# A change to a kernel

A Trainium2 kernel in Tile. Each change is traced through the code before it is run; then its result is given, and at the end why.

## The inputs

From the reference program:

~~~python
D_MODEL = 2048
BATCH = 1
SEQ = 512
DEPTH = 1
HEAD_DIM = 64
RWKV_WIDTH = 3 * D_MODEL // 8
POOL_WIDTH = D_MODEL // 4
SB_WIDTH = D_MODEL - RWKV_WIDTH - POOL_WIDTH
D_MIX = RWKV_WIDTH + POOL_WIDTH + SB_WIDTH
RWKV_HEADS = RWKV_WIDTH // HEAD_DIM
SB_HEADS = SB_WIDTH // HEAD_DIM
DECAY_RANK = 64
ICLR_RANK = 64
POOL_WINDOWS = (2, 4, 8, 16)
POOL_GROUPS = len(POOL_WINDOWS)
POOL_GROUP_WIDTH = POOL_WIDTH // POOL_GROUPS
SB_BLOCK = 128
RMS_EPS = 1e-6
GN_EPS = 64e-5
A_COLS = 4 * RWKV_WIDTH + DECAY_RANK + ICLR_RANK
B_COLS = 2 * POOL_WIDTH
C_COLS = 4 * SB_WIDTH
IN_COLS = A_COLS + B_COLS + C_COLS
_first_inputs = first_inputs
_narrow_inputs = first_inputs
DEPTH_2 = 2
CHUNK = 64
N_LEFT_CHUNKS = 8
BAND = (N_LEFT_CHUNKS + 1) * CHUNK
A_HEADS = 16
A_HEAD_DIM = 64
A_WIDTH = A_HEADS * A_HEAD_DIM
MAX_REL = 128
N_REL = 2 * MAX_REL + 1
S5_WIDTH = D_MODEL // 2
S5_GROUP = 16
S5_GROUPS = S5_WIDTH // S5_GROUP
S5_STATE = 64
DT_MIN = 0.001
DT_MAX = 0.1
EPS = 1e-6
def setup_inputs(seed=0):
    out = dict(first_inputs(seed))
    for name, value in second_inputs(seed + 1).items():
        if name != "x":
            out[name + "_2"] = value
    return out
def setup_inputs(seed=0):
    import zlib
    import numpy as np
    out = dict(_drawn_inputs(seed))
    spreads = {}
    factors = {'k_k': 7.946,
     'norm_even_g_2': 8.0,
     'w_in_even_2': 8.0,
     'rel_bias_2': 8.0,
     's5_lambda_re_2': 64.0,
     's5_lambda_im_2': 64.0,
     's5_log_dt_2': 64.0,
     's5_b_re_2': 64.0,
     's5_b_im_2': 64.0,
     's5_c_re_2': 64.0,
     's5_c_im_2': 64.0,
     's5_d_2': 8.0,
     'w_glu_2': 8.0,
     'b_glu_2': 30.462,
     'w_out_even_2': 8.0,
     'norm_odd_g_2': 8.0,
     'w_in_odd_2': 8.0,
     'b_forget_2': 8.0,
     'w_out_odd_2': 8.0}
    for name, (base, spread) in spreads.items():
        noise = np.random.default_rng([zlib.crc32(name.encode()), seed]).standard_normal(out[name].shape)
        drawn = base * np.exp(spread * noise) if base else spread * noise
        out[name] = __import__('jax').numpy.asarray(drawn.astype(out[name].dtype))
    for name, factor in factors.items():
        out[name] = (out[name] * factor).astype(out[name].dtype)
    return out
~~~

## The kernel

This version passes the check below. Parts that the changes do not touch are left out, as marked.

~~~python
import math
from contextlib import ExitStack
from collections import deque
from itertools import chain
import concourse.bass as bass
import concourse.tile as tile
from concourse import mybir
F32 = mybir.dt.float32
F32R = mybir.dt.float32r
I32 = mybir.dt.int32
BF16 = mybir.dt.bfloat16
AF = mybir.ActivationFunctionType
OP = mybir.AluOpType
PSUM = bass.MemoryType.PSUM
T = 512
KT = 16
QOFF = (512, 1024, 640, 0)
KOFF = (0, 512, 1024, 896)
BANK = ((0, 512), (512, 512), (1024, 256))
FIRST = (24,6,0)
POOL_AT = (5,5,11,11)
CHUNK = 4
RING = 4
SPLIT_AT = 1
# ... lines 25 to 31 stand in the diff
ODD_STEPS = ((4,20),16)
LAST_STEPS = ((4,16),14)
S5_STEPS = (0,10,6,16,0)
GRAM_WAIT = 2
FIRST_STEPS = 8
POOL_STEPS = 14
X_AFTER = (0,2,4,7)
NORM_AHEAD = 4
X_PRIORITY = 50
X_RING = 2
# ... lines 42 to 86 left out
def weights():
# ... lines 88 to 93 left out
    def out(name):
        first = [x for k in (0, 8) for c in (0, 1) for x in unit(name, c, k + 8, k)]
        if name == "w_out_odd_2":
            return first + units(name, *range(2, KT))
        return first + units(name, *range(2, KT - 2)) + [(name, c, k) for k in range(0, KT, CHUNK) for c in (KT - 2, KT - 1)]
# ... lines 99 to 116 left out
class Kern:
    def __init__(self, ctx, tc, A, out, dbg=None):
# ... lines 119 to 124 left out
        self.weights, self.loaded, self.parts = deque(self.plan), deque(), deque()
# ... lines 126 to 129 left out
        self.const = ctx.enter_context(tc.tile_pool(name="const", bufs=1))
        self.hl = ctx.enter_context(tc.tile_pool(name="hl", bufs=16))
        self.w = ctx.enter_context(tc.tile_pool(name="w", bufs=2))
        self.ps = ctx.enter_context(tc.tile_pool(name="ps", bufs=2, space=PSUM))
# ... lines 134 to 138 left out
    def add(self, out, a, b, eng=None):
# ... lines 140 to 142 left out
    def act(self, out, x, f, bias=None, scale=1.0):
        if bias is None:
            self.nc.scalar.activation(out, x, f, scale=scale)
        else:
            self.nc.scalar.activation(out, x, f, bias=bias, scale=scale)
    def copy(self, out, x, scale=1.0):
        self.nc.scalar.activation(out, x, AF.Copy, scale=scale)
    def split(self, hi, lo, x):
        self.copy(hi, x)
        self.sub(lo, x, hi.bitcast(F32))
# ... lines 153 to 155 left out
    def constants(self, tmp):
        nc, c = self.nc, self.const
        jp = tmp.tile([128, 128], I32, name="jp")
# ... lines 159 to 170 left out
        for h in (0, 1):
            r = slice(64 * h, 64 * h + 64)
            nc.vector.tensor_scalar(self.mk2[r, 0], jp[r, r], 0.0, None, op0=OP.is_ge)
            nc.vector.tensor_scalar(self.mk2[r, 1], jp[r, r], 0.0, -1.0 if h == 0 else 1.0, op0=OP.is_gt, op1=OP.mult)
        blk = tmp.tile([128, 128], F32, name="blk")
        nc.vector.memset(blk, 0.0)
        for h in (0, 1):
            nc.vector.memset(blk[64 * h:64 * h + 64, 64 * h:64 * h + 64], 1.0)
        mr = lambda name: c.tile([128, 128], F32R, name=name)
        self.blk_r = mr("blk_r")
        self.copy(self.blk_r, blk)
# ... lines 182 to 191 stand in the diff
        self.copy(self.ones_r, self.one.to_broadcast([128, 128]))
        self.suf_r = c.tile([128, 128], F32R, name="suf_r")
        nc.vector.tensor_scalar(self.suf_r, jp, 0.0, None, op0=OP.is_lt)
        self.omu = c.tile([128, 25], F32, name="omu")
        o, w = _PV["mu_a"]
        nc.vector.tensor_scalar(self.omu, self.pvt[:, o:o + w], -1.0, 1.0, op0=OP.mult, op1=OP.add)
        o, w = _PV["k_a"]
        self.oka = c.tile([128, 6], F32, name="oka")
        nc.vector.tensor_scalar(self.oka, self.pvt[:, o:o + w], -0.5, 1.0, op0=OP.mult, op1=OP.add)
# ... lines 201 to 214 left out
    def load_w(self, offset=200):
        if self.weights:
            name, c, k = at = self.weights.popleft()
            wr = self.w.tile([128, CHUNK, 128], F32, name="wr", bufs=RING)
            with self.tc.high_priority(offset=offset):
                self.nc.sync.dma_start(wr, self.A[name][c][:, k:k + CHUNK, :])
            self.loaded.append((at, wr))
    def split_w(self):
        if self.loaded:
# ... lines 224 to 231 left out
            else:
                self.split(wh, wl, wr)
            self.parts.append((at, wh, wl))
            self.load_w()
    def dense(self, name, c, acts, ps, k0=0, k1=None):
# ... lines 237 to 242 left out
        for k in range(k0, k1 or n):
# ... lines 244 to 246 left out
            if i == 0:
                if not self.parts:
                    self.split_w()
                w, wh, wl = self.parts.popleft()
                self.used += 1
                assert w == (name, c, k), (w, name, c, k)
            if i == SPLIT_AT:
                while len(self.parts) < self.lead and self.loaded:
                    self.split_w()
            hi, lo = acts[k]
            nc.tensor.matmul(ps, wh[:, i], hi, start=(k == 0), stop=False)
            nc.tensor.matmul(ps, wh[:, i], lo, start=False, stop=False)
            nc.tensor.matmul(ps, wl[:, i], hi, start=False, stop=(k == n - 1))
            yield
    def forget(self, w, acts, ps):
        for k, a in enumerate(acts):
            for i, x in enumerate(a):
                self.nc.tensor.matmul(ps[0:48], w[:, k], x, start=(k + i == 0), stop=(k == KT - 1 and i == 1))
            yield
    def dense_halves(self, name, units, acts, ps):
# ... lines 267 to 269 left out
        for s in (slice(0, T // 2), slice(T // 2, T)):
            for c, p in zip(units, ps):
                for k in range(n):
                    i = k % CHUNK
                    if not s.start:
                        if i == 0:
                            if not self.parts:
                                self.split_w()
                            w[c, k] = self.parts.popleft()[1:]
                        if i == SPLIT_AT:
                            while self.loaded and len(self.parts) < RING - 1:
                                self.split_w()
                    wh, wl = w[c, k - i]
                    hi, lo = acts[k]
                    nc.tensor.matmul(p[:, s], wh[:, i], hi[:, s], start=(k == 0), stop=False)
                    nc.tensor.matmul(p[:, s], wh[:, i], lo[:, s], start=False, stop=False)
                    nc.tensor.matmul(p[:, s], wl[:, i], hi[:, s], start=False, stop=(k == n - 1))
                    yield
    def pump(self, n):
        for _ in range(n):
# ... lines 290 to 294 left out
                next(self.extra, None)
    def big(self):
        return self.ps.tile([128, 512], F32, name="big", bufs=2)
    def early(self):
        return self.ps.tile([128, 512], F32, name="pa", bufs=2)
    def small(self):
        return self.ps.tile([128, 512], F32, name="sm", bufs=4)
    def ring(self, pool, name, bufs):
        return lambda dt=F32: pool.tile([128, T], dt, name=name, bufs=bufs)
# ... lines 304 to 335 stand in the diff
    def newton(self, m, y, t):
        V = self.nc.vector
        V.tensor_scalar(y, m.bitcast(I32), -0.5, 1597463007.0, op0=OP.mult, op1=OP.add)
        y = y.bitcast(F32)
        for _ in range(3):
            self.mul(t, y, y)
            V.scalar_tensor_tensor(t, t, -0.5, m, op0=OP.mult, op1=OP.mult)
            V.scalar_tensor_tensor(y, t, 1.5, y, op0=OP.add, op1=OP.mult)
        return y
    def sums(self, ps, hi, lo, mat):
        self.nc.tensor.matmul(ps, mat, hi, start=True, stop=False)
        self.nc.tensor.matmul(ps, mat, lo, start=False, stop=True)
        return ps
    def sumsq(self, pool, ssq, o, x, ring=None):
# ... lines 350 to 352 left out
        sq = ring() if ring else pool.tile([128, T], F32, name="sq", bufs=2)
        self.act(sq, x, AF.Square)
        if o < KT - 1:
            self.add(ssq, ssq, sq, eng=self.nc.gpsimd)
        return sq
    def out_operands(self, pool, yd):
        acts, tiles = [], []
        def load(k, n=KT - 1):
            while len(acts) < min(k + 1, n):
                while len(acts) + len(tiles) < min(k + 3, KT - 1):
                    tiles.append(pool.tile([128, T], F32, name="yl"))
                    self.nc.sync.dma_start(tiles[-1], yd[len(acts) + len(tiles) - 1])
                acts.append(self.operand(tiles.pop(0)))
# ... lines 366 to 369 left out
        ps = [self.big(), self.big()]
# ... lines 371 to 384 left out
    def out_last(self, x, name):
        for _ in self.stream:
            pass
        acts, ps, main = self.out_first
        acts.append(self.operand(x))
        finish(main)
        finish(self.dense(name, 1, acts, ps[1], 8))
    def make_acts(self, xs, gain=None):
        acts = []
        for k, x in enumerate(xs):
            acts.append(self.operand(x, None if gain is None else self.pv(gain, k)))
        return acts
    def operand(self, x, gain=None, eng=None, by=lambda t: t):
        hi = self.hl.tile([128, T], F32R, name="hi")
        lo = self.hl.tile([128, T], F32R, name="lo")
        if gain is None:
            self.split(by(hi), by(lo), x)
            return hi, lo
        if eng is None:
            self.copy(hi, x, scale=gain)
        else:
            eng.tensor_scalar(hi, x, gain, None, op0=OP.mult)
        self.nc.vector.scalar_tensor_tensor(lo, x, gain, hi.bitcast(F32), op0=OP.mult, op1=OP.subtract)
        return hi, lo
    def token_rs(self, pool, sums, n=4, lag=4):
        nc = self.nc
        V = nc.vector
        ps = self.early()
        for b in range(n):
            for i, s in enumerate(sums):
                nc.tensor.matmul(ps[:, b:b + 1], s[:, 128 * b:128 * b + 128], self.one, start=(i == 0),
                                 stop=(i == len(sums) - 1))
        small = lambda dt=F32: pool.tile([128, n], dt, name="nr", bufs=4)
        yield
        m = small()
        V.tensor_scalar(m, ps[:, 0:n], 1.0 / 2048, 1e-6, op0=OP.mult, op1=OP.add)
        y = self.newton(m, small(I32), small())
        for _ in range(lag):
            yield
        ps = self.early()
        for b in range(n):
            self.spread(ps[:, 128 * b:128 * b + 128], y[:, b:b + 1].to_broadcast([128, 128]))
        rs = self.const.tile([128, T], F32, name="rs", bufs=2)
        self.copy(rs[:, 0:128 * n], ps[:, 0:128 * n])
        return rs, ps
    def first(self, main, side, wait):
        out = []
        def steps():
            out.append((yield from side))
        finish(beside(main, steps(), wait))
        return out[0]
    def block1(self):
        nc, tc, A = self.nc, self.tc, self.A
        V = nc.vector
        self.pvt = self.const.tile([128, _nv], F32, name="pvt")
        yd = self.dram.tile([KT, 128, T], F32, name="y1")
        fr = ExitStack()
        self.fr = fr.enter_context(tc.tile_pool(name="fr", bufs=2))
        with tc.tile_pool(name="rk", bufs=1) as rp:
            acts = []
            tm = self.ring(rp, "tm", 9)
            xs = [self.fr.tile([128, 8, 3, 64], F32, name="RKV") for _ in range(2)]
            xs.append(rp.tile([128, 2, 8, 3, 64], F32, name="GT").rearrange("p a c x t -> p (a c) x t"))
            xs += [self.fr.tile([128, 8, 2, 64], F32, name="BK") for _ in range(2)]
# ... lines 449 to 451 left out
            ps = [self.small() for _ in FIRST]
# ... lines 453 to 459 left out
            def norm():
                sq = None
                for o in range(KT):
                    sq = self.sumsq(rp, ssq, o, xs[o], tm)
                    for _ in range(SQUARE_RATE):
                        yield
                self.add(ssq, ssq, sq)
                return (yield from self.token_rs(rp, [ssq], lag=RS_LAG_1))
            def main():
# ... lines 469 to 471 left out
                for i in range(n * KT):
# ... lines 473 to 475 left out
                    while len(acts) < min(KT, CHUNK * (j // (n * CHUNK)) + min(CHUNK, j % (n * CHUNK) + 1)):
                        acts.append(self.operand(xs[len(acts)], self.pv("norm_g", len(acts))))
# ... lines 478 to 482 left out
            with tc.manual_schedule(engines={nc.sync.engine}):
                nc.sync.dma_start(self.pvt, A["pv"])
                load(X_FIRST)
                with tc.tile_pool(name="tmp", bufs=1) as tmp:
                    self.constants(tmp)
                rs, _ = self.first(main(), norm(), SQUARE_WAIT)
            self.where = 0
            self.pre = {("w_in", c): t for c, t in zip(FIRST, ps)}
            self.rwkv(rp, tm, yd, acts, rs)
        with ExitStack() as st:
            fr = st.enter_context(fr)
            yl = st.enter_context(tc.tile_pool(name="yl", bufs=4))
            par = st.enter_context(tc.tile_pool(name="par", bufs=1))
            with tc.tile_pool(name="sb", bufs=2) as sp:
                tm = self.ring(sp, "tm", 8)
# ... lines 498 to 504 left out
    def out_proj(self, yl, yd, W, xold, gain, name, after, prep=False):
        nc, A = self.nc, self.A
        xd = self.dram.tile([KT, 128, T], F32, name=name)
        with ExitStack() as st:
# ... lines 509 to 515 left out
            if forget:
# ... lines 517 to 519 left out
                for i in (0, 16):
                    self.copy(wf[:, :, i:i + 16], w)
# ... lines 522 to 524 left out
            for o in range(KT):
                while len(xts) < 2 and o + len(xts) < KT:
                    xts.append(op.tile([128, T], F32, name="xr", bufs=X_RING))
                    with self.tc.high_priority(offset=X_PRIORITY):
                        self.nc.sync.dma_start(xts[-1], xold[o + len(xts) - 1])
                if not pss and o < KT - 2:
                    pss.append(self.big())
                    for _ in self.dense(W, o, acts, pss[0]):
                        next(steps, None)
                elif not pss:
                    pss = [self.big(), self.big()]
                    for k in range(0, KT, CHUNK):
                        for i in (0, 1):
                            for n, _ in enumerate(self.dense(W, o + i, acts, pss[i], k, k + CHUNK)):
                                next(steps, None)
                                n = k + n - 1
                                if i and 0 <= n < KT - 2:
                                    new.append(self.operand(xs[n], self.pv(gain, n)))
# ... lines 543 to 545 left out
                xs.append(xn)
# ... lines 547 to 549 left out
                sq = self.sumsq(op, ssq, o, xn)
                if o >= KT - 2:
                    new.append(self.operand(xn, self.pv(gain, o)))
# ... lines 553 to 555 left out
            for at, ps in zip(after, (self.small(), self.big())):
                main.append(self.forget(wf, new, ps) if at[0] == "w_forget_2" else self.dense(*at, new, ps))
                self.pre[at] = ps
            self.add(ssq, ssq, sq)
            rs, _ = self.first(chain(*main), self.token_rs(op, [ssq], lag=RS_LAG), RS_WAIT[forget])
        return xd, new, rs
    def softmax(self, pool, S, bias, n0):
        nc = self.nc
        V = nc.vector
# ... lines 565 to 567 left out
        for b in range(4):
            t, o, n = S[b]
            V.tensor_tensor_reduce(Pm[:, QOFF[b]:QOFF[b] + n], t[:, o:o + n], bias(b), 1.0, -3e38, OP.add, OP.max,
                                   mx[:, b:b + 1])
        V.tensor_scalar(mx, mx, -1.0, None, op0=OP.mult)
        for b in range(4):
            n = 128 * b + 128
            d = Pm[:, QOFF[b]:QOFF[b] + n]
            nc.scalar.activation(d, d, AF.Exp, bias=mx[:, b:b + 1], accum_out=sm[:, b:b + 1])
# ... lines 577 to 583 left out
    def parts_of(self, ring, x):
        hi, lo = ring(F32R), ring(F32R)
        self.split(hi, lo, x)
        return hi, lo
# ... lines 588 to 592 left out
    def turn(self, Pm, PT, lo=None):
        nc = self.nc
        ps = [self.small() for _ in range(3)]
# ... lines 596 to 600 left out
        for (o, n), t in zip(BANK, ps):
            self.copy(PT[:, o:o + n], t[:, 0:n])
            if lo is not None:
                self.sub(lo[:, o:o + n], t[:, 0:n], PT[:, o:o + n].bitcast(F32))
    def stacked_q(self, pool, q):
        out = []
        for p in (0, 1):
            h, o = slice(64 * p, 64 * p + 64), slice(64 - 64 * p, 128 - 64 * p)
            t = pool.tile([128, T], F32R, name="q2", bufs=2)
            self.copy(t[h], q[h])
            self.sub(t[o], q[h], t[h].bitcast(F32))
            out.append(t)
        return out
    def second_parts(self, pool):
        self.kl = [pool.tile([128, T], F32R, name="kl%d" % p, bufs=1) for p in (0, 1)]
        for p, t in enumerate(self.kl):
            self.nc.gpsimd.memset(t[64 - 64 * p:128 - 64 * p].bitcast(F32), 0.0)
    def stacked_k(self, pool, k):
        out = []
        for p, lo in enumerate(self.kl):
            h, o = slice(64 * p, 64 * p + 64), slice(64 - 64 * p, 128 - 64 * p)
            t = pool.tile([128, T], F32R, name="k2", bufs=2)
            self.copy(t[h], k[h])
            self.sub(lo[h], k[h], t[h].bitcast(F32))
            self.copy(t[o], k[h])
            out.append((t, lo))
        return out
    def scores(self, out, p, a, b, q2, k2, flip):
        for i, k in enumerate(k2[p]):
# ... lines 630 to 632 left out
    def qblocks(self):
        z = [self.small() for _ in range(3)]
        return [(z[QOFF[b] // 512], QOFF[b] % 512, 128 * b + 128) for b in range(4)]
    def even(self, xd, acts, rs):
        nc, tc, A = self.nc, self.tc, self.A
        V = nc.vector
        W = "w_in_even_2"
        yd = self.dram.tile([KT, 128, T], F32, name="y2")
        with tc.tile_pool(name="yl", bufs=4) as yl:
            with tc.tile_pool(name="ys", bufs=8) as ysp:
                ys = []
                with tc.tile_pool(name="ye", bufs=16) as yp:
                    y = []
                    with tc.tile_pool(name="s5", bufs=2) as ep:
# ... lines 647 to 672 left out
                    with tc.tile_pool(name="ev", bufs=2) as ep:
# ... lines 674 to 676 left out
                        def front(j):
# ... lines 678 to 681 left out
                            tb = []
                            for p in (0, 1):
                                tb.append(ep.tile([128, 512], F32, name="tb", bufs=4))
# ... lines 685 to 711 left out
                        for j in range(8):
                            q, k, v, tb = ready.pop(j)
# ... lines 714 to 766 left out
    def s5_params(self, keep, pool):
        nc, A = self.nc, self.A
        V = nc.vector
# ... lines 770 to 816 left out
        self.act(cn, ang, AF.Sin, scale=0.5)
        for _ in range(4):
# ... lines 819 to 857 left out
        sq = [(self.s5er, self.s5ei)]
# ... lines 859 to 862 left out
        for i in range(8):
            gs = slice(4 * i, 4 * i + 4)
            fr, fi = (pool.tile([128, 4, 128], F32, name=x, bufs=1) for x in ("fr", "fi"))
# ... lines 866 to 878 left out
    def s5_prep(self, pool):
        nc, A = self.nc, self.A
        V = nc.vector
# ... lines 882 to 921 left out
        for f in range(4):
            gs = slice(8 * f, 8 * f + 8)
            wide = lambda t: t[:, gs, None].to_broadcast([128, 8, 16])
            Br, Bi, Cn = (pool.tile([128, 8, 16], F32, name="s5b", bufs=6) for _ in range(3))
            yield from self.cmul(Br, Bi, wide(cr), wide(ci), bc[:, 0, gs], bc[:, 1, gs], tmw)
            Cr, Ci = bc[:, 2, gs], bc[:, 3, gs]
            V.tensor_scalar(Cn, Ci, -1.0, None, op0=OP.mult)
            AB = yield from expand((3, 2, 1, 0), Br, Bi, False, wide)
            for _ in range(POOL_STEPS):
                yield
            g = self.small()
# ... lines 933 to 938 left out
            V.tensor_tensor(kt, wide(dsk), md[:, None, :].to_broadcast([128, 8, 16]), op=OP.mult)
# ... lines 940 to 944 left out
            for i in (0, 1):
                for q in range(2):
                    g = self.small()
# ... lines 948 to 951 left out
                    self.copy(w, g)
                    yield
                    self.nc.sync.dma_start(self.s5w[2 * f + q, :, i, :], w)
            CA = yield from expand((1, 2, 3, 4), Cr, Ci, True, wide)
# ... lines 956 to 964 left out
    def s5_tile(self, ep, U, k3, ysp, i, ys):
        nc = self.nc
        V = nc.vector
        P = nc.gpsimd
        gs = slice(4 * i, 4 * i + 4)
# ... lines 970 to 976 left out
        for a in (0, 1):
            h = slice(64 * a, 64 * a + 64)
            self.copy(k3[h, :, a].rearrange("p q (c t) -> p q t c", t=4), kr[h].rearrange("p q (t c) -> p q t c", t=4))
        fr, fi = (ph[:, x].rearrange("p (g m) -> p g m", g=4) for x in (0, 1))
        rh = ep.tile([128, 4, 128], F32, name="rh", bufs=1)
        self.copy(rh, self.s5rho[:, gs, None].to_broadcast([128, 4, 128]))
        P.memset(rh[:, :, 0:1], 0.0)
        self.pump(S5_STEPS[0 if i else 1])
        wr, wi = self.small(), self.small()
# ... lines 986 to 989 left out
        tm = lambda: ep.tile([128, 512], F32, name="s5", bufs=7)
        zr, zi, a, b = (tm() for _ in range(4))
        self.mul(zr, wr, f(fr))
        self.mul(a, wi, f(fi))
        self.mul(zi, wi, f(fr))
# ... lines 995 to 1001 left out
        for p, q, op in ((zr, zi, OP.subtract), (zi, zr, OP.add)):
# ... lines 1003 to 1006 left out
            self.mul(c, p, fr[:, :, 0:127])
            self.mul(d, q, fi[:, :, 0:127])
            self.tt(x[:, :, 1:128], c, d, op, P)
            X.append(x)
        self.pump(S5_STEPS[3])
        g = self.small()
# ... lines 1013 to 1024 left out
        ys.append(y)
    def odd(self, xd, acts, rs):
        nc, tc, A = self.nc, self.tc, self.A
        V = nc.vector
        W = "w_in_odd_2"
        yd = self.dram.tile([KT, 128, T], F32, name="y3")
        yl = self.ctx.enter_context(tc.tile_pool(name="yl", bufs=4))
        with tc.tile_pool(name="od", bufs=2) as ep:
                tm, qk = self.ring(ep, "tm", 3), self.ring(ep, "qk", 4)
                gr = self.ring(ep, "gate", 3)
                ps = self.pre.pop(("w_forget_2", 0))
                f = tm()
                self.copy(f[0:16], ps[32:48])
# ... lines 1038 to 1045 left out
                self.act(l, l, AF.Exp, scale=-1.0)
                self.act(l, l, AF.Ln, bias=1.0)
                V.scalar_tensor_tensor(f, f, 0.0, l, op0=OP.min, op1=OP.subtract)
                cum = ep.tile([16, T], F32, name="cum", bufs=1)
                on = ep.tile([16, T], F32, name="on", bufs=1)
# ... lines 1051 to 1059 left out
                def columns():
                    ps = self.small()
# ... lines 1062 to 1066 left out
                def front(h):
                    q = yield from self.projected(tm, h, acts, rs, W, scale=1.0 / math.sqrt(128))
# ... lines 1069 to 1082 left out
                def gate(h, v):
                    vt = []
                    def turn():
                        vt.append(self.token_major(ep, v, parts=True))
                        yield
                    z = yield from beside(self.projected(gr, 48 + h, acts, rs, W, scale=0.5), turn(), 2)
# ... lines 1089 to 1092 left out
                for h in range(16):
# ... lines 1094 to 1101 left out
                    P = self.softmax(ep, S, lambda b: D[:, QOFF[b]:QOFF[b] + 128 * b + 128], wait[0][0])
# ... lines 1103 to 1107 left out
                    o = self.small()
# ... lines 1109 to 1120 left out
        with tc.tile_pool(name="fin", bufs=3) as op:
# ... lines 1122 to 1125 left out
            for o in range(KT - 2):
# ... lines 1127 to 1136 left out
                self.copy(xn, xn, scale=self.pv("final_norm_g_2", o))
            units = KT - 2, KT - 1
            xts = []
            for o in units:
                xts.append(op.tile([128, T], F32, name="xr"))
# ... lines 1142 to 1147 left out
            def add(i, s):
                xn = x[:, units[i], s]
                self.add(xn, ps[i][:, s], xts[i][:, s])
                sq = op.tile([128, T], F32, name="sq", bufs=2)[:, s]
                self.act(sq, xn, AF.Square)
                if i == 0:
                    self.add(ssq[:, s], ssq[:, s], sq, eng=nc.gpsimd)
                self.copy(xn, xn, scale=self.pv("final_norm_g_2", units[i]))
                return sq
            def scale(s, r, every, *groups):
# ... lines 1158 to 1165 left out
            a, b = slice(0, T // 2), slice(T // 2, T)
# ... lines 1167 to 1169 left out
            sq = add(1, a)
            steps(FINAL_STEPS)
            rs = self.first((steps(1) for _ in range(KT - FINAL_STEPS)), self.token_rs(op, [ssq[:, a], sq], 2, FINAL_LAG), 0)
            add(0, b)
            for _ in scale(a, rs, 2, *((o, o + 4) for o in range(0, KT, 4))):
                steps(4)
            finish(main)
            sq = add(1, b)
            rs = finish(self.token_rs(op, [ssq[:, b], sq], 2, 0))
            finish(scale(b, rs, 4, (0, 2), (2, 6), (6, 10), (10, 14), (14, 16)))
    def shifted(self, ring, c, acts, rs, out=None, scale=None):
        nc = self.nc
        t = yield from self.projected(ring, c, acts, rs, scale=scale)
        if out is None:
            out = ring()
        self.copy(out, t, scale=self.omu[:, c:c + 1])
# ... lines 1186 to 1188 left out
    def projected(self, ring, c, acts, rs, w="w_in", scale=None, order=None):
        ps = self.pre.pop((w, c), None)
# ... lines 1191 to 1193 left out
        t = ring()
# ... lines 1195 to 1197 left out
        elif scale is None:
            self.mul(t, ps, rs)
        else:
            self.nc.vector.scalar_tensor_tensor(t, ps, scale, rs, op0=OP.mult, op1=OP.mult)
        return t
    def rwkv(self, pool, tm, yd, acts, rs):
        nc = self.nc
        V = nc.vector
# ... lines 1206 to 1209 left out
        tb = self.ring(pool, "tb", 4)
        ready = {}
        def front(j):
            RKV = self.fr.tile([128, 8, 3, 64], F32, name="RKV")
            BK = self.fr.tile([128, 8, 2, 64], F32, name="BK")
            up = pool.tile([128, 128], F32, name="up", bufs=2)
            self.nc.sync.dma_start(up, self.A["upA"][:, 128 * j:128 * j + 128])
            k = yield from self.shifted(tm, 6 + j, acts, rs)
            kk, sq, Pi, P, b = (tm() for _ in range(5))
            self.copy(kk, k, scale=self.pv("k_k", j))
            self.act(sq, kk, AF.Square)
            PT = pool.tile([128, 8], F32, name="PT", bufs=2)
            ks = []
            def decay():
                both = self.early(), self.early()
                for i, ps in enumerate(both):
                    h = slice(64 * i, 64 * i + 64)
                    nc.tensor.matmul(ps, up[h], wdad[h], start=True, stop=True)
                for t, ps, bias in zip((Pi, b), both, ("w0", "a0")):
                    self.act(t, ps, AF.Tanh, bias=self.half[bias][:, j:j + 1], scale=0.5)
                V.tensor_scalar(Pi, Pi, 0.5, 0.5, op0=OP.mult, op1=OP.add)
                V.tensor_tensor_scan(P, self.reset.rearrange("p c t -> p (c t)"), Pi, 0.0, OP.mult, OP.add)
                self.act(Pi, P, AF.Exp, scale=C05)
                self.act(P, P, AF.Exp, scale=-C05)
                yield
                def use(_, y):
# ... lines 1236 to 1242 stand in the diff
                self.mul(k2, k2, k)
                V.scalar_tensor_tensor(b, b, 1.0, kk, op0=OP.add, op1=OP.mult)
                V.scalar_tensor_tensor(BK[:, :, 0, :], ch(b), 0.5, ch(Pi), op0=OP.mult, op1=OP.mult)
                self.mul(BK[:, :, 1, :], ch(k2), ch(Pi))
                ks.append(k2)
            gate = yield from beside(self.shifted(tm, 18 + j, acts, rs,
                                                  out=pool.tile([128, T], F32, name="gate", bufs=2), scale=0.5),
                                     decay(), RWKV_WAIT[0])
# ... lines 1251 to 1253 left out
            def bonus():
# ... lines 1255 to 1263 left out
                hi, lo = tm(F32R), tm(F32R)
                self.split(hi, lo, bo)
                for _ in range(4):
                    yield
                self.copy(bon, self.sums(self.early(), hi, lo, self.blk_r))
            vt = yield from beside(self.shifted(tm, 12 + j, acts, rs), bonus(), 0)
            self.copy(RKV[:, :, 2, :], ch(vt))
            self.mul(bon, bon, vt)
            ready[j] = RKV, BK, PT, bon, gate
        def norm(j, g, bon, gate):
            hi, lo = tb(F32R), tb(F32R)
            self.split(hi, lo, g)
            for _ in range(3):
                yield
            gc = self.sums(self.small(), hi, lo, self.cen_r)
            yc, sq = tb(), tb()
            self.copy(yc, gc)
            self.act(sq, yc, AF.Square)
            def use(_, y):
                self.mul(yc, yc, y)
                self.act(yc, yc, AF.Identity, bias=self.pv("gn_b", j), scale=self.pv("gn_g", j))
                self.add(bon, bon, yc)
                self.mul(bon, bon, gate)
# ... lines 1287 to 1294 stand in the diff
            self.stream = chain(*self.pools(j, pool, tm, yd, acts, rs),
                                front(j + 1) if j < 5 else self.stick_front(tm, 0, acts, rs))
            RKV, BK, PT, bon, gate = ready.pop(j)
            if j:
                pump(GRAM_WAIT)
            GT = pool.tile([128, 2, 8, 3, 64], F32, name="GT")
            for c0 in (0, 4):
                gs = self.small(), self.small()
                for c in range(4):
                    for p, g in enumerate(gs):
                        h = slice(64 * p, 64 * p + 64)
                        nc.tensor.matmul(g[:, 128 * c:128 * c + 128], BK[h, c0 + c, :, :],
                                         RKV[h, c0 + c, 0:2, :], start=True, stop=True)
                for p, g in enumerate(gs):
                    V.tensor_tensor(GT[:, p, c0:c0 + 4, 0:3:2, :],
                                    g.rearrange("p (c a t) -> p c a t", c=4, a=2),
                                    self.mk2[:, None, :, :].to_broadcast([128, 4, 2, 64]), op=OP.mult)
# ... lines 1312 to 1315 left out
            KM = []
            for c0 in (0, 4):
                g = self.small()
                for c in range(4):
                    nc.tensor.transpose(g[:, 128 * c:128 * c + 128], BK[:, c0 + c, :, :], self.ident)
                for p in (0, 1):
                    self.copy(GT[:, p, c0:c0 + 4, 1, :],
                              g.rearrange("p (c a t) -> p c a t", c=4, a=2)[:, :, p, :])
                pump(RWKV_STEPS[1])
                g = self.small()
# ... lines 1326 to 1328 left out
                self.copy(UV[64:128, c0:c0 + 4, :, :], g[64:128])
                KM.append(pool.tile([64, 4, 2, 2, 64], F32, name="KM", bufs=2))
                self.copy(KM[-1][:, :, :, 0, :], g[0:64])
                pump(RWKV_STEPS[1])
            pump(RWKV_STEPS[10])
            for c0 in (0, 4):
                g = self.small()
# ... lines 1336 to 1339 left out
                for p in (0, 1):
                    self.copy(KM[c0 // 4][:, :, p, 1, :], g[64 * p:64 * p + 64, 0:256].rearrange("p (c t) -> p c t", c=4))
# ... lines 1342 to 1346 left out
            for c0 in (0, 4):
                Wn.append(pool.tile([64, 2, 4, 64], F32, name="Wn", bufs=2))
                g = self.small()
# ... lines 1350 to 1354 left out
                for p in (0, 1):
                    h = slice(64 * p, 64 * p + 64)
                    self.copy(Wn[-1][:, p], gv[h, :, 0, :])
                    self.copy(UV[0:64, c0:c0 + 4, p, :], gv[h, :, 1, :])
                pump(RWKV_STEPS[5] if c0 else 0)
            for c0 in (0, 4):
                g = self.small()
# ... lines 1362 to 1367 left out
                self.add(QE[:, c0:c0 + 4, 1, :], gv[:, :, 1, :],
                         self.id2[:, None, :].to_broadcast([128, 4, 64]))
                pump(RWKV_STEPS[6] if c0 else 0)
            Fs = pool.tile([128, 8, 64], F32, name="Fs")
            g = self.small()
# ... lines 1373 to 1376 left out
            V.tensor_tensor(Fs, g.rearrange("p (c t) -> p c t", c=8), PT[:, :, None].to_broadcast([128, 8, 64]),
# ... lines 1378 to 1380 left out
            for c in range(1, 7):
                g = self.small()
                for p in (0, 1):
                    h = slice(64 * p, 64 * p + 64)
# ... lines 1385 to 1387 left out
                S.append(st)
                pump(RWKV_STEPS[8])
            g = self.small()
# ... lines 1391 to 1394 left out
            for c in range(1, 8):
                for p in (0, 1):
                    h = slice(64 * p, 64 * p + 64)
# ... lines 1398 to 1408 left out
    def invert(self, pool, GT):
        nc = self.nc
        V = nc.vector
# ... lines 1412 to 1414 left out
        for q in (0, 1):
            h = slice(32 * q, 32 * q + 32)
# ... lines 1417 to 1422 left out
        for j in range(1, 15):
# ... lines 1424 to 1426 left out
            self.mul(tv, X[:, j + 1:16, j:j + 1].to_broadcast([64, n, j]),
                     X[:, j:j + 1, 0:j].to_broadcast([64, n, j]), G)
            self.add(X[:, j + 1:16, 0:j], X[:, j + 1:16, 0:j], tv, G)
        return X
    def inverse(self, pool, GT, X):
        nc = self.nc
        V = nc.vector
        XE = pool.tile([64, 16, 32], F32, name="xa", bufs=2)
        XF = pool.tile([64, 2, 16, 16], F32, name="xa", bufs=2)
        for e in (0, 1):
            m = self.m16[0:64, e:e + 1]
            self.copy(XE[:, :, 16 * e:16 * e + 16], X, scale=m)
            self.copy(XF[:, e], X, scale=m)
# ... lines 1440 to 1447 left out
        half = ((0, slice(0, 32)), (32, slice(32, 64)))
        g = self.small()
# ... lines 1450 to 1456 left out
        self.copy(T1, g3(g), scale=self.m16[0:64, 1:2])
        self.pump(INVERSE_STEPS[2])
        g = self.small()
# ... lines 1460 to 1471 left out
        g = self.small()
# ... lines 1473 to 1476 left out
        self.copy(T1[32:64], g3(g)[32:64])
        self.pump(RWKV_STEPS[4])
        g = self.small()
# ... lines 1480 to 1483 left out
        self.copy(XT[0:32, :, 0:32], XC[0:32], scale=-1.0)
        self.copy(XT[32:64, :, 32:64], XC[32:64], scale=-1.0)
        self.copy(XT[0:32, :, 32:64], g3(g)[0:32], scale=-1.0)
# ... lines 1487 to 1490 left out
    def pool_mix(self, pool, tm, yd, acts, rs, g):
        nc = self.nc
        pw = pool.tile([128, 128], F32, name="pw", bufs=1)
# ... lines 1494 to 1497 left out
        while n < win:
            s2 = tm()
            self.add(s2[:, n:T], s[:, n:T], s[:, 0:T - n])
            self.copy(s2[:, 0:n], s[:, 0:n])
# ... lines 1502 to 1507 left out
        gate = yield from self.projected(tm, 29 + g, acts, rs, scale=0.5)
        self.silu(gate, tm(), gate)
        ps = self.early()
        nc.tensor.matmul(ps, pw, d, start=True, stop=True)
        nc.vector.scalar_tensor_tensor(gate, ps, self.pv("pool_scale", g), gate, op0=OP.mult, op1=OP.mult)
        self.nc.sync.dma_start(yd[POOL_TILE[g]], gate)
    def token_major(self, pool, t, parts=False):
        ps = self.early()
# ... lines 1516 to 1518 left out
        vt = pool.tile([128, 4, 128], F32R if parts else F32, name="vt", bufs=2)
        self.copy(f(vt), ps)
        if not parts:
            return vt
        lo = pool.tile([128, 4, 128], F32R, name="vl", bufs=2)
        self.sub(f(lo), ps, f(vt).bitcast(F32))
        return vt, lo
    def stick_front(self, tm, j, acts, rs, pool=None):
        nc = self.nc
        V = nc.vector
        RKV = self.fr.tile([128, 8, 3, 64], F32, name="RKV").rearrange("p c x t -> p (c x t)")
        BK = self.fr.tile([128, 8, 2, 64], F32, name="BK").rearrange("p c x t -> p (c x t)")
        q, k, gate, vt = (t[:, o:o + T] for t, o in ((RKV, 0), (RKV, T), (RKV, 2 * T), (BK, 0)))
        x = []
        for out, c, gain in ((q, 33 + j, self.qg8), (k, 39 + j, self.pv("kn_g"))):
            t = yield from self.projected(tm, c, acts, rs)
            sq = tm()
            self.act(sq, t, AF.Square)
            x.append((out, t, gain, sq))
        def use(i, y):
            out, t, gain, _ = x[i]
            V.scalar_tensor_tensor(out, t, gain, y, op0=OP.mult, op1=OP.mult)
            if pool:
                two.append((self.stacked_k if i else self.stacked_q)(pool, out))
# ... lines 1543 to 1550 stand in the diff
                nc.tensor.transpose(ps[:, 128 * b:128 * b + 128], v[:, 128 * b:128 * b + 128], self.ident)
            self.copy(vt, ps)
            yield
        yield from beside(self.projected(lambda: gate, 51 + j, acts, rs, scale=0.5), turn(), STICK_WAIT[1])
        self.silu(gate, tm(), gate)
        self.ready[j] = *(two or (q, k)), vt.rearrange("p (b c) -> p b c", b=4), gate
    def causal(self, t):
        d = t.rearrange("p (b n) -> p b n", n=256)[:, 0::2, 0:128]
        self.mul(d, d, self.m_lt[:, None, :].to_broadcast([128, 3, 128]))
        self.mul(t[:, 896:1024], t[:, 896:1024], self.m_lt)
    def stick(self, pool, tm, yd, acts, rs, yl):
        nc = self.nc
        V = nc.vector
        OFF = KOFF
        def values(j, vt, W, gate):
            o = self.small()
            for b in range(4):
                n = 512 - 128 * b
                for p in (0, 1):
                    h = slice(64 * p, 64 * p + 64)
# ... lines 1571 to 1577 left out
        for j in range(6):
# ... lines 1579 to 1585 left out
            sums = []
            self.where = 2 if j else 1
            for p in (0, 1):
                z = [self.small() for _ in range(3)]
                at = lambda b: (z[OFF[b] // 512], OFF[b] % 512)
                for b in (0, 1, 3, 2):
                    t, o = at(b)
                    self.scores(t[:, o:o + 512 - 128 * b], p, slice(128 * b, 512), slice(128 * b, 128 * b + 128), q, k,
# ... lines 1594 to 1596 left out
                for (o, n), t in zip(BANK, z):
                    self.act(L[:, o:o + n], t[:, 0:n], AF.Abs)
                self.act(L, L, AF.Exp, scale=-1.0)
                self.act(L, L, AF.Ln, bias=1.0)
                self.pump(STICK_STEPS[p][0])
                for (o, n), t in zip(BANK, z):
# ... lines 1603 to 1606 left out
                hi = pool.tile([128, 1280], F32R, name="sbh", bufs=2)
                lo = pool.tile([128, 1280], F32R, name="sbo", bufs=2)
                self.split(hi, lo, N)
                sums.append((E, hi, lo))
# ... lines 1611 to 1613 left out
            for p, (E, hi, lo) in enumerate(sums):
                s = [self.small() for _ in range(3)]
                for b in (0, 1, 3, 2):
                    t, o = s[OFF[b] // 512], OFF[b] % 512
                    mm = []
                    for b2 in range(b, 4):
                        n = 512 - 128 * b2
                        for x in (hi, lo):
                            mm.append((t[:, o + 128 * (b2 - b):o + 128 * (b2 - b) + n],
                                       self.suf_r if b2 == b else self.ones_r, x[:, OFF[b2]:OFF[b2] + n]))
                    for i, (o_, l_, r_) in enumerate(mm):
                        nc.tensor.matmul(o_, l_, r_, start=(i == 0), stop=(i == len(mm) - 1))
                for (o, n), t in zip(BANK, s):
                    self.sub(E[:, o:o + n], E[:, o:o + n], t[:, 0:n])
                self.act(E, E, AF.Exp)
# ... lines 1629 to 1631 left out
            last = j, vt, [E for E, _, _ in sums], gate
# ... lines 1633 to 1649 left out
def prep(inputs):
# ... lines 1651 to 1653 left out
    tiles = lambda w: np.ascontiguousarray(
        w.reshape(w.shape[0] // 128, 128, w.shape[1] // 128, 128).transpose(2, 1, 0, 3))
    pv = []
    for n in _PV:
# ... lines 1658 to 1660 left out
        pv.append(cols(v))
# ... lines 1662 to 1664 left out
    at = [(RW_AT + POOL_TILE + SB_AT).index(k) for k in range(KT)]
# ... lines 1666 to 1677 left out
    at = np.arange(128)[:, None] + 384 - np.arange(512)[None, :]
    A["tb"] = r[:, np.clip(at, -128, 128) + 128]
# ... lines 1680 to 1704 left out
~~~

## The check

Each version is built for the chip and then run in the instruction-level simulator with its race detector on. The run must end, and the outputs must be finite and agree with the reference within bounds. A version can fail by a data race, a semaphore race, a deadlock, NaN or inf, wrong values, a read of memory that it has not written, or a refusal by the build. The simulator fills memory that was never written with NaN and refuses most reads of bytes that still belong to an earlier tile. Tile gives a tile its slot at its first write; tiles of one tag take their slots in the order in which the code first writes them, while other ready work may be reordered; a deadlock over slots is found when the kernel is built. The race detector takes semaphore waits and drains, with what follows from them, as order. Queue order serves between TensorE's matmuls and transposes, except in the row-tile case below; on another engine it does not order a compute instruction's write after an earlier compute instruction's read, whatever the distance. It also counts as data races, when nothing orders them, two engines on one PSUM bank and 32-partition quadrant, reads included; two matmuls from different row tiles of one tiling mode into one bank and quadrant; and two Pool instructions in which different Q7 cores both read or both write the same 16 partitions, the cores being counted from each operand's start partition. A wait on an engine's compute instruction covers its earlier compute instructions. Most reads of SBUF or PSUM bytes last written under another tensor's name are refused, padding included.

## Change 1, to the kernel above

~~~diff
--- before.py
+++ after.py
@@ -25,7 +25,7 @@
 EXTRA_RATE = (.4,.5,.5,.5)
 RWKV_WAIT = (5,(2,2,4))
 STICK_WAIT = (8,6)
-HEAD_LAG = (3,5,7)
+HEAD_LAG = (0,4,0)
 RWKV_STEPS = (0,0,0,(13,6),4,4,3,3,3,1,1)
 STICK_STEPS = ((7,7),(9,7),(4,8),(4,11))
 EVEN_STEPS = ((3,8),(6,8),10)
@@ -182,10 +182,14 @@
         self.cen_r = mr("cen_r")
         V = nc.vector
         V.scalar_tensor_tensor(self.cen_r, blk, -1.0 / 64, self.ident, op0=OP.mult, op1=OP.add)
-        self.heads = c.tile([128, 2], F32, name="heads")
-        V.tensor_copy(self.heads, blk[:, 0:128:64])
+        self.mean_r = mr("mean_r")
+        self.copy(self.mean_r, blk, scale=1.0 / 64)
         self.ident_r = mr("ident_r")
         self.copy(self.ident_r, self.ident)
+        self.floors = {}
+        for f in (1e-6, 64e-5):
+            self.floors[f] = c.tile([128, 1], F32, name="floor%d" % len(self.floors))
+            V.memset(self.floors[f], f)
         self.one = c.tile([128, 1], F32, name="one")
         nc.vector.memset(self.one, 1.0)
         self.ones_r = mr("ones_r")
@@ -304,32 +308,31 @@
     def silu(self, g, t, half):
         self.act(t, half, AF.Tanh)
         self.nc.vector.scalar_tensor_tensor(g, t, 1.0, half, op0=OP.add, op1=OP.mult)
-    def head_rs(self, pool, ring, sqs, ops, use, lag=4):
-        nc = self.nc
-        V = nc.vector
-        n = 8 * len(sqs)
-        ps = self.early()
-        for i, sq in enumerate(sqs):
-            for b in range(4):
-                nc.tensor.matmul(ps[:, 8 * i + 2 * b:8 * i + 2 * b + 2], sq[:, 128 * b:128 * b + 128], self.heads,
-                                 start=True, stop=True)
-        small = lambda name, dt=F32: pool.tile([128, n], dt, name=name, bufs=2)
-        m = small("hm")
-        ops(m, ps[:, 0:n])
-        y = self.newton(m, small("hy", I32), small("ht"))
-        wide = []
-        for i in range(len(sqs)):
-            wide.append(ring())
-            V.tensor_copy(wide[i].rearrange("p (g c) -> p g c", c=64),
-                          y[:, 8 * i:8 * i + 8, None].to_broadcast([128, 8, 64]))
+    def head_rs(self, ring, sqs, mat, op, floor, use, lag):
+        V = self.nc.vector
+        parts = []
+        for sq in sqs:
+            parts.append((ring(F32R), ring(F32R)))
+            self.split(*parts[-1], sq)
         for _ in range(lag):
             yield
-        for i, t in enumerate(wide):
-            ps = self.early()
-            for b in range(4):
-                n = slice(128 * b, 128 * b + 128)
-                self.spread(ps[:, n], t[:, n])
-            use(i, ps)
+        first = []
+        for sq, (hi, lo) in zip(sqs, parts):
+            ps = self.sums(self.early(), hi, lo, mat)
+            y, t = sq, ring()
+            if op == OP.add:
+                self.act(y, ps, AF.Ln, bias=self.floors[floor])
+            else:
+                V.tensor_scalar(y, ps, floor, None, op0=op)
+                self.act(y, y, AF.Ln)
+            first.append((ps, y, t))
+        for _, y, _ in first:
+            self.act(y, y, AF.Exp, scale=-0.5)
+        for i, (ps, y, t) in enumerate(first):
+            V.scalar_tensor_tensor(t, y, -0.5, y, op0=OP.mult, op1=OP.mult)
+            V.scalar_tensor_tensor(t, ps, floor, t, op0=op, op1=OP.mult)
+            V.scalar_tensor_tensor(y, t, 1.5, y, op0=OP.add, op1=OP.mult)
+            use(i, y)
             yield
     def spread(self, out, y):
         self.nc.tensor.transpose(out, y, self.ident)
@@ -1236,7 +1239,7 @@
                     self.mul(kk, kk, y)
                     self.mul(RKV[:, :, 1, 1:64], ch(kk)[:, :, 1:64], ch(P)[:, :, 0:63])
                     V.tensor_copy(RKV[:, :, 1, 0:1], ch(kk)[:, :, 0:1])
-                yield from self.head_rs(pool, tm, [sq], lambda m, s: V.tensor_scalar(m, s, 1e-24, None, op0=OP.max), use, HEAD_LAG[0])
+                yield from self.head_rs(tm, [sq], self.blk_r, OP.max, 1e-24, use, HEAD_LAG[0])
                 V.tensor_copy(PT, ch(P)[:, :, 63])
                 k2 = tm()
                 self.act(k2, b, AF.Identity, bias=self.oka[:, j:j + 1], scale=self.half["k_a"][:, j:j + 1])
@@ -1287,8 +1290,7 @@
                 self.nc.sync.dma_start(yd[j], bon)
             for _ in range(3):
                 yield
-            yield from self.head_rs(pool, tb, [sq], lambda m, s: V.tensor_scalar(m, s, 1.0 / 64, 64e-5, op0=OP.mult,
-                                                                            op1=OP.add), use, HEAD_LAG[1])
+            yield from self.head_rs(tb, [sq], self.mean_r, OP.add, 64e-5, use, HEAD_LAG[1])
         finish(front(0))
         pump = self.pump
         for j in range(6):
@@ -1543,8 +1545,7 @@
         two = []
         v = yield from beside(
             self.projected(tm, 45 + j, acts, rs),
-            self.head_rs(self.fr, tm, [y for _, _, _, y in x],
-                         lambda m, s: V.tensor_scalar(m, s, 1.0 / 64, 1e-6, op0=OP.mult, op1=OP.add), use, HEAD_LAG[2]), STICK_WAIT[0])
+            self.head_rs(tm, [y for _, _, _, y in x], self.mean_r, OP.add, 1e-6, use, HEAD_LAG[2]), STICK_WAIT[0])
         def turn():
             ps = self.early()
             for b in range(4):
~~~

### Trace

1. The hunks in diff order.
   - `HEAD_LAG` goes from (3,5,7) to (0,4,0). It sets the yields between preparing operands and issuing the head sums.
   - `constants`: `heads` [128,2] is removed. `mean_r` [128,128] F32R is added, along with `floors`, two [128,1] F32 tiles named floor0 and floor1 in pool const.
   - `head_rs`: the narrow matmuls, `newton`, the tags hm/hy/ht, the wide tiles and the transposes are gone. Now come an hi/lo split in the caller's ring, two block matmuls per `sq` into an `early` bank (tag pa, 2 slots), Ln, Exp and one Newton step.
   - Three call sites change: `decay` (ring tm, 9 slots), `norm` (tb, 4 slots) and `stick_front` (tm, 9 slots in rk and 8 in sb).

2. Constants. Are the new bytes written before use?
   - `self.copy(self.mean_r, blk, scale=1.0 / 64)` follows the memsets of `blk`, and `blk_r` is copied from the same tile. The value 1/64 is a power of two, so it is exact.
   - `V.memset(self.floors[f], f)` writes each floor. The keys are 1e-6 and 64e-5, and the `OP.add` calls pass exactly 64e-5 and 1e-6. The `OP.max` call never looks up the dictionary.
   - The two floors carry different names, so they do not share a bufs=1 slot.
   - No printed line still reads `self.heads`. `spread` is still defined for `token_rs`. Const growth is about half a KiB per partition, and three small tags leave.

3. Algebra of `decay`.
   - `sums` computes `blk_r.T @ hi + blk_r.T @ lo`. With 64×64 blocks of ones, each output partition holds its own head's sum of squares for each token, already broadcast. That is the [128,512] layout that the old `use(i, ps)` received.
   - y = max(ps, 1e-24), then ln, then exp(-0.5·ln) = x^-0.5. Next t = -0.5·y², t = max(ps, floor)·t, y = (t+1.5)·y. This is Newton's step for 1/sqrt, with the right sign.
   - At the floor, y is 1e12 and y² is 1e24, both finite in fp32. A slightly negative hi+lo sum is clamped before Ln.

4. Algebra of the `add` sites. Ln takes 1·ps + bias, with ps = sumsq/64 and the bias equal to the floor. The Newton line uses `(ps add floor) * t`, so it is the same x. The old code formed sum/64 + eps, so the values agree. A small relative error e in the Ln/Exp seed becomes about 1.5e². Even e = 1e-4 leaves 1.5e-8. The shipped exp error of up to 165 ULP is about 2e-5, well inside that. Ln's input is positive because the split sum differs from a non-negative sum of squares only by a small relative rounding, and the positive floor is added to it.

5. Operand legality.
   - The matmuls have an F32R stationary [128,128] and an F32R moving [128,512]. The output is 512 fp32, exactly one 2 KiB bank, in one accumulation group with start then stop.
   - `V.scalar_tensor_tensor(t, ps, floor, t, ...)` has one PSUM and one SBUF tensor input. The Trainium skill's PSUM page forbids only two PSUM tensor inputs on VectorE.
   - The outputs y and t are fp32 in SBUF, and the ScalarE bias is a [128,1] SBUF operand. No Pool instruction is added.
   - y is the same tile as `sq`. The split reads it before Ln overwrites it, and Tile tracks that WAR.

6. Can `early` (2 slots) deadlock?
   - With one sq, ps is allocated, and its last read, the stt, comes with no yield between. The use then reads y, not ps.
   - With two sqs in `stick_front`, ps0 and ps1 fill both slots. ps0 is last read before `use(0, y)`, and then a yield leaves ps1 live.
   - Another generator may then take one slot: `norm` takes one at a time, and `turn()` starts only after this `beside`. Does the main `projected` dense use pa as well? Its allocation is left out. However, `both = self.early(), self.early()` in `decay` runs beside such a dense, five steps into it, and would then have one slot for its two tiles. So the accumulation printed there is likely not in pa.
   - That leaves one free slot, and one is enough.

7. Can tm deadlock in `front`?
   - Live at the split are k, kk, sq, Pi, P and b, six in all. hi and lo make 8 of 9.
   - The lag is 0, so no yield separates the split from `sums`, and the concurrent `shifted` cannot write its own t while hi and lo are held. After the sums both are free.
   - t is first written at its stt, when hi and lo are free, giving 7. The main t may then raise this to 8, which is the old peak with one wide tile. It fits, even with one more resident tile.

8. tm in `stick_front`, sb phase, 8 slots.
   - Before `beside`, two t and two sq tiles are live: 4. The splits add hi0, lo0, hi1 and lo1, making 8. All slots are full, but nothing is in excess.
   - The lag is 0, so the four matmuls come next with no yield, and the four operands are released. `t = ring()` in the first loop writes nothing; its slot comes at the first write in the third loop. At i=0 there are 4+1 live. At i=1 q's t and sq are gone.
   - Would v come before the splits? `STICK_WAIT[0]` is 8 and the dense has 16 steps, so v is written later.
   - In `stick`, do other tm tiles stay live across a pump? The visible E, hi, lo and L-like tiles are [128,1280] and have names other than tm, and part of `values` is left out. No printed line holds one. In rk there is a ninth slot. This count is the tightest one for tm.

9. tb in `norm`, 4 slots.
   - hi and lo are released by the `cen_r` sums. yc and sq then make 2 live, and the new hi' and lo' make 4, held across the four lag yields.
   - t is first written after the `mean_r` sums, so hi' and lo' are free. It does not need yc's slot, because slots come from a free pool.
   - Could the next g arrive while four are held? Whatever ring g uses, norm has about 3+3+4+1 steps, one fewer than before (the lag fell by one), and a whole `j` of pumps precedes the next g. The handoff lines are left out, and nothing printed shows an overlap.

10. Consumers. `self.mul(kk, kk, y)`, `self.mul(yc, yc, y)` and the stt with gain read y in SBUF, at full [128,512] shape and starting at partition 0. y is distinct from kk, yc and t. The generator resumes after `use` and touches only the next pair. `V.tensor_copy(PT, ...)` after `yield from` is untouched.

11. Weighing. The arithmetic, layouts, dtypes and initialisation all close. The riskiest new accesses are the four split tiles in `stick_front`, which fill tm to 8 of 8. They are closed by `HEAD_LAG[2]` = 0, with the sums issued before any yield or write of t. The remaining risk is a slot deadlock through lines left out. The forecast is a pass.

Verdict before the run: it passes the check (chance of passing: 80 in 100).

### Result

The version passed the check. It also gave the right result on a Trainium2 chip.

## Why change 1 passed

A near version deadlocked:

~~~text
DeadlockException: Deadlock detected!
Tile floor_135 (needed by I-136, InstMemset from kernel.py::192) is waiting for a slot of tag 'floor' (without tag= or offset=, a tile's tag is its name) of pool 'const' (bufs=1); all of that tag's slots are held by floor_133.
Tile wr_194 (needed by I-195, InstDMACopy from kernel.py::224) is waiting for a slot of tag 'wr' (without tag= or offset=, a tile's tag is its name) of pool 'w' (bufs=4); all of that tag's slots are held by wr_100, wr_180, wr_92, wr_96.
[cut]
~~~

From that version to this one:

~~~diff
--- before.py
+++ after.py
@@ -189,5 +189,5 @@
         self.floors = {}
         for f in (1e-6, 64e-5):
-            self.floors[f] = c.tile([128, 1], F32, name="floor")
+            self.floors[f] = c.tile([128, 1], F32, name="floor%d" % len(self.floors))
             V.memset(self.floors[f], f)
         self.one = c.tile([128, 1], F32, name="one")
~~~

The easiest place to break was the pair of persistent constants. `const` is opened with `bufs=1`, and the loop `for f in (1e-6, 64e-5)` creates two tiles in it. Both must stay live, because `self.act(y, ps, AF.Ln, bias=self.floors[floor])` reads them much later: 64e-5 in `norm`, 1e-6 in `stick_front`. The line `name="floor%d" % len(self.floors)` evaluates to floor0, then floor1. The length is taken before the insertion, so the names differ, and so do the tags and slots.

The near version wrote `name="floor"` for both. Its message states the rule that decides the case: without `tag=` or `offset=`, a tile's tag is its name. floor_135, needed by the `InstMemset`, waits for the only slot, held by floor_133. The later readers of floor_133 are still to come, so the slot is not released. The tile wr_194, which waits behind four held slots, is likely a consequence: the readers of the holders stand behind the blocked memset. The message is cut and does not show that link.

The other risk is the `tm` ring. In `stick_front`, two t, two sq and four split tiles make eight, and the smaller printed ring has eight slots. `HEAD_LAG[2]` is 0, so the sums follow with no yield, and `t` is first written after the matmuls that release the split tiles.

The trace in hindsight. The forecast was right. Step 2 decided it: "The two floors carry different names, so they do not share a bufs=1 slot" rules out the very fault of the near version. Step 7 is false in "the old peak with one wide tile", said of 8. In the old code sq was dead once the narrow matmuls had read it, and the main t is written only after `decay` has ended, so k, kk, Pi, P, b and one wide tile make 6. The new peak is 8, two more, still within 9. Step 7's "The main t may then raise this to 8" is false too: `use(0, y)` follows the write of t with no yield, so t and y are done with before the main t is written. The 8 are those at the split. Steps 6, 8 and 9 rested partly on left-out lines: the dense bank, the workings of `beside` and the other ring users. The passing build settles their slot deadlock doubts, and the check and chip run confirm the values worked out in steps 3 and 4.

To carry over. When a change creates long-lived tiles in a loop inside a `bufs=1` pool, with no larger `bufs=` of their own, evaluate each name or tag per trip and check that tiles live together do not share one. When it adds split tiles to a ring, count the live tiles up to the first yield.
